# A change to a kernel

A Trainium2 kernel in raw Bass. Each change is traced through the code before it is run; then its result is given, and at the end why.

## The inputs

From the reference program:

~~~python
D_MODEL = 1024
BATCH = 1
SEQ = 2048
DEPTH = 1
D_MIX = D_MODEL
D_REC = D_MIX // 2
D_ATT = D_MIX - D_REC
N_LRU_BLOCKS = 8
LRU_BLOCK = D_REC // N_LRU_BLOCKS
LRU_C = 8.0
CONV_WIDTH = 4
HEAD_DIM = 64
N_HEADS = D_ATT // HEAD_DIM
DILATED_PATTERNS = ((128, 1), (512, 4), (2048, 16))
ROPE_THETA = 10000.0
NORM_EPS = 1e-6
NEG_INF = -1e30
D_IN_PROJ = 2 * D_REC + 4 * D_ATT
SPLIT_IDX = (D_REC, 2 * D_REC, 2 * D_REC + D_ATT, 2 * D_REC + 2 * D_ATT, 2 * D_REC + 3 * D_ATT)
DEPTH_2 = 2
GRID_W = 64
CTX_LEN = 256
BRANCH = 256
MIX_WIDTH = 4 * BRANCH
CONV_K = 3
ATT_HEADS = 4
ATT_KV_HEADS = 2
Q_BLOCK = 128
HG_HEADS = 4
HG_DK = BRANCH // HG_HEADS
HG_DV = BRANCH // HG_HEADS
HG_CHUNK = 64
FN_GROUPS = 4
FN_DIM = BRANCH // FN_GROUPS
EPS = 1e-6
IN_SPLITS = (256, 256, 256, 256,
             256, 128, 128, 256,
             256, 256, 256, 256, 256,
             256, 256)
IN_COLS = 3584
_drawn_inputs = setup_inputs
def setup_inputs(seed=0):
    out = dict(first_inputs(seed))
    for name, value in second_inputs(seed + 1).items():
        if name != "x":
            out[name + "_2"] = value
    return out
def setup_inputs(seed=0):
    import zlib
    import numpy as np
    out = dict(_drawn_inputs(seed))
    spreads = {}
    factors = {'conv_b': 3.954,
     'b_rg_a': 30.417,
     'b_rg_x': 8.0,
     'ctx_2': 8.0,
     'c_ctx_2': 8.0,
     'b_mod_2': 2.754,
     'q_norm_g_2': 8.0,
     'k_norm_g_2': 8.0,
     'hgrn_lb_2': 6.21,
     'hgrn_norm_g_2': 4.027}
    for name, (base, spread) in spreads.items():
        noise = np.random.default_rng([zlib.crc32(name.encode()), seed]).standard_normal(out[name].shape)
        drawn = base * np.exp(spread * noise) if base else spread * noise
        out[name] = __import__('jax').numpy.asarray(drawn.astype(out[name].dtype))
    for name, factor in factors.items():
        out[name] = (out[name] * factor).astype(out[name].dtype)
    return out
~~~

## The kernel

This version passes the check below. Parts that the changes do not touch are left out, as marked.

~~~python
from contextlib import ExitStack, contextmanager
import numpy as np
import concourse.bass as bass
from concourse import mybir
F32 = mybir.dt.float32
F32R = mybir.dt.float32r
I32 = mybir.dt.int32
ALU = mybir.AluOpType
ACT = mybir.ActivationFunctionType
AXX = mybir.AxisListType.X
P = 128
D = 1024
S = 2048
KT = D // P
NT = S // P
CH = 512
GC = 256
# ... lines 18 to 22 left out
HD = 64
# ... lines 24 to 28 left out
        self.h, self.base = handle, 0
    def at(self, n):
        return self.base + n
class Env:
    def __init__(self, nc, A):
        self.nc, self.A = nc, A
# ... lines 35 to 41 left out
    def sem(self, name):
        if name not in self.sems:
            if self.free:
                self.sems[name] = self.free.pop()
            else:
                self.made += 1
                self.sems[name] = Sem(self.stack.enter_context(self.nc.semaphore(f"{name}_{self.made}")))
        return self.sems[name]
# ... lines 50 to 53 left out
        before = set(self.sems)
        yield
        self.retire(*sorted(n for n in self.sems if n not in before and n not in LASTING))
    def sb(self, ctx, name, shape, dt=F32):
        self.n_names += 1
        return ctx.enter_context(self.nc.sbuf_tensor(f"{name}_{self.n_names}", shape, dt))
# ... lines 60 to 62 left out
    def banks(self, ctx, name, n):
        self.n_names += 1
        return [ctx.enter_context(self.nc.psum_tensor(f"{name}{i}_{self.n_names}", [P, CH], F32)) for i in range(n)]
    def load_groups(self, eng, upto):
        for g in range(self.loaded, min(upto, len(self.groups))):
            if g >= 2:
                eng.wait_ge(self.sem("w_used").h, g - 1)
            ap, c0 = self.groups[g]
            eng.dma_start(self.wring[:, g % 2, :, :],
                          ap[:, c0:c0 + GC].rearrange("(k p) c -> p k c", p=P)).then_inc(self.sem(f"w_loaded{g % 2}").h, 16)
        self.loaded = max(self.loaded, min(upto, len(self.groups)))
    def group_here(self, eng, g):
        eng.wait_ge(self.sem(f"w_loaded{g % 2}").h, 16 * (g // 2 + 1))
        return self.wring[:, g % 2, :, :]
class Link:
    def __init__(self, eng, sem):
        self.eng, self.sem, self.n = eng, sem, 0
    def __call__(self, ins):
        self.n += 1
        ins.then_inc(self.sem.h, 1)
# ... lines 83 to 89 stand in the diff
        ("norm_g_2", A["norm_g_2"], 16), ("conv_b", A["conv_b"], 4), ("b_rg_a", A["b_rg_a"], 4), ("b_rg_x", A["b_rg_x"], 4),
        ("lru_lambda", A["lru_lambda"], 4), ("conv_w", A["conv_w"], 16), ("norm_rec", A["norm_rec"], 4),
        ("norm_att", A["norm_att"], 4), ("b_ada", A["b_ada"], 24),
        ("b_mod_2", A["b_mod_2"], 48), ("conv_w_2", A["conv_w_2"], 12), ("hgrn_lb_2", A["hgrn_lb_2"], 8),
        ("hgrn_norm_g_2", A["hgrn_norm_g_2"], 4),
    ]
    place, tile, at = {}, 0, 0
    for name, _, n in rows:
        if at + n > P:
            tile, at = tile + 1, 0
        place[name] = (tile, at)
        at += n
    used = [max((p[1] + n) for (name, _, n), p in ((r, place[r[0]]) for r in rows) if p[0] == t) for t in range(tile + 1)]
# ... lines 103 to 110 stand in the diff
        ang = env.sb(ctx, "angle", [P, NT, 32])
        nn = env.sb(ctx, "turns", [P, NT, 32])
# ... lines 113 to 142 stand in the diff
            dve.memset(env.mhalf[:, :], -0.5)
            dve.memset(env.ones[:, :], 1.0).then_inc(env.sem("ones_set").h, 1)
            dve.wait_ge(ld.h, n_ld)
            dve.tensor_copy(env.levmask[:, :, :, :], levm[:, :, :, :])
            dve.tensor_copy(posf[:, :], posi[:, :]).then_inc(env.sem("pos_float").h, 1)
            dve.wait_ge(tr.h, 1)
            for t in range(nt):
                ins = dve.tensor_copy(env.vcols[:, t, 0:used[t]], ps[:, t * P:t * P + used[t]])
            ins.then_inc(ev.h, 1)
            dve.memset(env.eps[:, :], EPS)
            dve.wait_ge(ev.h, 1)
# ... lines 154 to 160 stand in the diff
            link(dve.tensor_scalar(nn[:, :, :], nn[:, :, :], -MAGIC, None, ALU.add))
            for part in TWO_PI_PARTS:
                link(dve.scalar_tensor_tensor(out=ang[:, :, :], in0=nn[:, :, :], scalar=-part, in1=ang[:, :, :],
# ... lines 164 to 169 left out
            for half in range(2):
                dve.tensor_copy(env.cosF[:, :, half, :], t1[:, :, :])
# ... lines 172 to 175 left out
            lam = env.cols("lru_lambda", 4)
# ... lines 177 to 182 left out
                link(dve.tensor_tensor(acc, acc, z2, ALU.mult))
                link(dve.tensor_scalar(acc, acc, 1.0 / n, None, ALU.add))
            link(dve.tensor_tensor(acc, acc, z, ALU.mult))
# ... lines 186 to 197 stand in the diff
            act.activation(env.sp[:, 0, :], env.sp[:, 4, :], ACT.Exp, scale=-1.0).then_inc(env.sem("lam_exp").h, 1)
            act.wait_ge(env.sem("lb_diff").h, 1)
            act.activation(env.lb[:, 0, :, :], env.lb[:, 2, :, :], ACT.Sigmoid).then_inc(env.sem("lb_done").h, 1)
            act.activation(env.lb[:, 1, :, :], env.lb[:, 2, :, :], ACT.Sigmoid, scale=-1.0).then_inc(env.sem("lb_done").h, 1)
# ... lines 202 to 275 stand in the diff
        for q in range(0, n, 4):
# ... lines 277 to 290 stand in the diff
        block = ctx.enter_context(nc.Block())
# ... lines 292 to 297 stand in the diff
            env.load_groups(sp, env.next_group + 2)
        @block.scalar
        def _(act):
            def evac(gi):
                g0, m, col, mod = groups[gi]
                for j in range(4):
                    k = 2 * j
                    act.wait_ge(tb.h, tb.at(8 * gi + k + 1))
                    act.activation(hT[:, k, col:col + m * P], ps[0][j % 2][:, 0:m * P], ACT.Identity,
                                   bias=mod[1][:, k:k + 1], scale=mod[0][:, k:k + 1]).then_inc(ev[0].h, 1)
            for i in range(len(tiles)):
                act.wait_ge(xl[i % RX].h, xl[i % RX].at(16 * (i // RX + 1)))
                if i >= 2:
                    act.wait_ge(sq.h, sq.at(i - 1))
                act.activation(junk[:, i % 2, :], x[:, i % RX, :], ACT.Square, accum_out=st[:, 0, i:i + 1]).then_inc(sq.h, 1)
# ... lines 313 to 316 left out
        def _(pool):
            for i in range(len(tiles)):
                pool.wait_ge(ms.h, ms.at(i + 1))
                pool.tensor_tensor(st[:, 2, i:i + 1], st[:, 1, i:i + 1], env.mhalf[:, :], ALU.pow).then_inc(rs.h, 1)
        @block.vector
        def _(dve):
            def evac(gi):
                g0, m, col, mod = groups[gi]
                for j in range(4):
                    k = 2 * j + 1
                    dve.wait_ge(tb.h, tb.at(8 * gi + k + 1))
                    dve.tensor_scalar(hT[:, k, col:col + m * P], ps[1][j % 2][:, 0:m * P], mod[0][:, k:k + 1],
                                      mod[1][:, k:k + 1], ALU.mult, ALU.add).then_inc(ev[1].h, 1)
            def mean(i):
                dve.wait_ge(sq.h, sq.at(i + 1))
                dve.tensor_scalar(st[:, 1, i:i + 1], st[:, 0, i:i + 1], 1.0 / D, EPS, ALU.mult, ALU.add).then_inc(ms.h, 1)
            mean(0)
            for i in range(len(tiles)):
# ... lines 335 to 337 left out
                dve.tensor_scalar(x[:, i % RX, :], x[:, i % RX, :], st[:, 2, i:i + 1], None, ALU.mult).then_inc(xn.h, 1)
# ... lines 339 to 345 left out
        def _(pe):
            for gi, (g0, m, col, mod) in enumerate(groups):
                pe.wait_ge(xn.h, xn.at(g0 + m))
                for k in range(KT):
                    n = 4 * gi + k // 2
                    if n >= 2:
                        pe.wait_ge(ev[k % 2].h, ev[k % 2].at(n - 1))
                    for j in range(m):
                        mm = pe.transpose(ps[k % 2][n % 2][:, j * P:(j + 1) * P],
                                          x[:, (g0 + j) % RX, k * P:(k + 1) * P], env.ident[:, :])
                    mm.then_inc(tb.h, 1)
# ... lines 357 to 361 left out
def stage_recurrent(env, hT, yaT, sumsq):
    nc, A = env.nc, env.A
# ... lines 364 to 369 left out
    with ExitStack() as ctx:
# ... lines 371 to 383 left out
        block = ctx.enter_context(nc.Block())
        @block.sync
        def _(sp):
            sp.wait_ge(env.sem("wg_zero").h, 1)
            for g, name in enumerate(("w_rg_a", "w_rg_x")):
                for b in range(8):
                    r = HD * (b % 2)
                    sp.dma_start(wg[r:r + HD, g, b // 2, r:r + HD], A[name][0, b, :, :]).then_inc(env.sem("wg_loaded").h, 16)
            env.load_groups(sp, g0 + 6)
# ... lines 393 to 437 left out
        def _(act):
            def take_x(c, q):
# ... lines 440 to 443 left out
                act.activation(xp[:, 3 + q * CH:3 + (q + 1) * CH], psx[n % 2][:, :], ACT.Copy).then_inc(xe.h, 1)
            def take_g(c, q):
# ... lines 446 to 449 left out
                act.activation(gs[:, c % 2, q * CH:(q + 1) * CH], psg[n % 2][:, :], ACT.Silu).then_inc(ge.h, 1)
# ... lines 451 to 453 left out
            for c in range(CT):
                if c >= 1:
                    act.wait_ge(ss.h, ss.at(c))
                for g, (dst, key) in enumerate(((rr, "b_rg_a"), (ii, "b_rg_x"))):
                    for q in range(NCH):
                        n = (2 * c + g) * NCH + q
                        act.wait_ge(gm.h, gm.at(n + 1))
                        act.activation(dst[:, q * CH:(q + 1) * CH], psr[n % 2][:, :], ACT.Sigmoid,
                                       bias=env.cols(key, 4)[:, c:c + 1]).then_inc(sg.h, 1)
# ... lines 463 to 478 left out
        def _(pool):
            pool.memset(wg[:, :, :, :], 0.0).then_inc(env.sem("wg_zero").h, 1)
            for c in range(CT):
                pool.wait_ge(sg.h, sg.at((2 * c + 2) * NCH))
                pool.wait_ge(cv.h, cv.at(c + 1))
                pool.tensor_tensor(ii[:, :], ii[:, :], xc[:, :], ALU.mult).then_inc(ix.h, 1)
        @block.vector
        def _(dve):
            link = Link(dve, env.sem("dve_chain"))
# ... lines 488 to 523 left out
def stage_qkvg(env, hT, QT, KTt, v_d, gb_d):
# ... lines 525 to 532 left out
    with ExitStack() as ctx:
# ... lines 534 to 537 left out
        ps = env.banks(ctx, "ps_proj", 4)
        pt = env.banks(ctx, "ps_qk", 2)
        block = ctx.enter_context(nc.Block())
        @block.sync
        def _(sp):
            env.load_groups(sp, g0 + 8)
            for i in range(NRO):
                sp.wait_ge(dv[i].h, dv[i].at(16 * (4 * NT // NRO)))
        @block.tensor
        def _(pe):
            def turn(b):
                st_n = 4 * (b + 1)
                pe.wait_ge(st.h, st.at(st_n))
                for pr in range(2):
                    n = 2 * b + pr
                    if n >= 2:
                        pe.wait_ge(tc.h, tc.at(n - 1))
                    for j in range(4):
                        mm = pe.transpose(pt[n % 2][:, j * P:(j + 1) * P], nat[:, (4 * b + j) % NRN, pr * P:(pr + 1) * P],
                                          env.ident[:, :])
                    mm.then_inc(tq.h, 1)
# ... lines 559 to 579 left out
        def _(act):
            def copy_turned(b):
                for pr in range(2):
# ... lines 583 to 586 left out
                    act.activation(dst, pt[n % 2][:, :], ACT.Copy, scale=-(HD ** -0.5) if g < 2 else 1.0).then_inc(tc.h, 1)
# ... lines 588 to 592 left out
            for u in range(4 * NT):
# ... lines 594 to 596 left out
                act.activation(vb[:, u % NRO, :], ps[u % 4][:, 0:GC], ACT.Copy if u < 2 * NT else ACT.Silu).then_inc(av.h, 1)
# ... lines 598 to 620 left out
        def _(pool):
            for r in range(4 * NT):
                pool.wait_ge(rd.h, rd.at(r + 1))
                if r >= NRN:
                    pool.wait_ge(tq.h, tq.at(2 * ((r - NRN) // 4) + 2))
                pool.tensor_tensor(nat[:, r % NRN, :], ta[:, r % 2, :], tb[:, r % 2, :], ALU.add).then_inc(st.h, 1)
# ... lines 627 to 631 left out
def stage_dilated(env, vspace, QT, KTt, v_d, res_d, mod_d):
# ... lines 633 to 655 left out
    with ExitStack() as ctx:
        V = vspace[:, :, :].rearrange("p (b x) s -> p b (x s)", b=2).rearrange("p b (t c) -> p b t c", c=H1 * HD)
        sc = env.sb(ctx, "scores", [P, 2, 4, 2 * P])
        pr = sc
# ... lines 660 to 666 left out
        ps = env.banks(ctx, "ps_score", 4)
        pt = env.banks(ctx, "ps_pt", 2)
        pv = env.banks(ctx, "ps_pv", 2)
        block = ctx.enter_context(nc.Block())
        @block.sync
        def _(sp):
# ... lines 673 to 699 left out
            for u in range(1, U, 2):
# ... lines 701 to 707 left out
                rows = res_d[p][q0:q0 + dil * (P - 1) + 1:dil, :]
# ... lines 709 to 716 left out
        def _(pe):
# ... lines 718 to 728 left out
            def turn(u):
                w = plan[u][5]
                pe.wait_ge(ex.h, ex.at(4 * (u + 1)))
                for b in range(2):
                    if u >= 1:
                        c = (tc0, tc1)[b]
                        pe.wait_ge(c.h, c.at(u))
                    for j in range(2):
                        for x in range(w):
                            mm = pe.transpose(pt[b][:, (j * w + x) * P:(j * w + x + 1) * P],
                                              pr[:, u % 2, 2 * b + j, x * P:(x + 1) * P], env.ident[:, :])
                    mm.then_inc(tm.h, 1)
# ... lines 741 to 779 left out
        def _(dve):
# ... lines 781 to 799 left out
            def keep(u):
# ... lines 801 to 803 left out
                row, got = mrow[:, y % 2, :], pv[u % 2][:, GC:2 * GC]
# ... lines 805 to 853 left out
def stage_output1(env, yaT, sumsq, res_d, gb_d, gate, h_d, gate_d, mod_d):
    nc, A = env.nc, env.A
# ... lines 856 to 859 left out
    ld = [env.sem(f"o_rows{i}") for i in range(NB)]
# ... lines 861 to 869 left out
    with ExitStack() as ctx:
# ... lines 871 to 894 left out
        block = ctx.enter_context(nc.Block())
        quad = lambda t: t.rearrange("p (a b) -> p a b", b=P)
        @block.sync
        def _(sp):
            def load_rows(t):
                if t >= NB:
                    sp.wait_ge(yb.h, yb.at(t - NB + 1))
                rows = slice(t * P, (t + 1) * P)
# ... lines 903 to 932 left out
        def _(pool):
# ... lines 934 to 937 left out
            for t in range(NT + 2):
                if t < NT:
# ... lines 940 to 944 left out
                    R = r[:, t % NB, :, :]
# ... lines 946 to 958 left out
        def _(pe):
            def turn(t):
                pe.wait_ge(yb.h, yb.at(t + 1))
                if t >= 1:
                    pe.wait_ge(tcl.h, tcl.at(t))
                for j in range(4):
                    mm = pe.transpose(pT[:, j * P:(j + 1) * P], ybn[:, t % 2, j * P:(j + 1) * P], env.ident[:, :])
                mm.then_inc(tm.h, 1)
            def part(v, x, banks, hi, lo, done):
                for half in range(2):
                    cols = slice(half * CH, (half + 1) * CH)
# ... lines 970 to 1052 left out
        def _(dve):
            link = Link(dve, env.sem("dve_chain"))
            def weigh(t):
# ... lines 1056 to 1067 left out
                for p in range(3):
                    rows = R[:, p, 0:o].rearrange("p (h e) -> p h e", e=HD)
                    ins = dve.tensor_tensor(rows, rows, s[:, 7 + p, :, None].to_broadcast([P, H1, HD]), ALU.mult)
                ins.then_inc(rm.h, 1)
            def modulation():
# ... lines 1073 to 1079 left out
                for l in range(2):
                    gain = env.vcols[:, gt, go + 8 * l:go + 8 * l + 8]
                    for v in range(2):
                        mods = env.mods[f"l{l}"]
# ... lines 1084 to 1095 left out
            for t in range(NT + 2):
                if 1 <= t < NT:
                    weigh(t)
                if t >= 2:
# ... lines 1100 to 1103 left out
                    for half in range(2):
                        sl = slice(half * CH, (half + 1) * CH)
# ... lines 1106 to 1133 left out
CTX = 256
W = S + CTX
WT = W // P
CHUNKS = [(q * CH, CH) for q in range(S // CH)] + [(S, CTX)]
class Split:
    def __init__(self, env, ctx, hT, jobs, KS, NB):
        self.KS, self.NB = KS, NB
        self.env, self.hT, self.jobs, self.g0 = env, hT, jobs, env.next_group
# ... lines 1142 to 1146 left out
        self.ps = env.banks(ctx, "ps_proj", 8)
# ... lines 1148 to 1152 left out
        self.first = [min(x for x, (g, _) in enumerate(self.chunks) if g == gg) * (KT // KS) for gg in range(len(jobs))]
# ... lines 1154 to 1160 left out
        env, KS, NB = self.env, self.KS, self.NB
# ... lines 1162 to 1184 left out
        env, KS, NB = self.env, self.KS, self.NB
# ... lines 1186 to 1211 left out
        env, KS, NB = self.env, self.KS, self.NB
# ... lines 1213 to 1243 left out
    def close(self):
        n, g = len(self.steps), len(self.jobs)
        for s_, c_ in ((self.fhs, n), (self.fls, n), (self.whs, 2 * g), (self.wls, 2 * g), (self.stp, n)):
            s_.base += c_
        for e, s_ in self.out.items():
            s_.base += sum(1 for gg, _ in self.chunks if self.jobs[gg][2] == e)
        self.env.next_group += g
# ... lines 1251 to 1254 left out
        block = ctx.enter_context(nc.Block())
# ... lines 1256 to 1264 left out
        def _(sp):
            env.load_groups(sp, proj.g0 + 3 + 1)
        @block.tensor
        def _(pe):
            proj.tensor(pe)
        @block.scalar
        def _(act):
            proj.scalar(act, take)
        @block.vector
        def _(dve):
            proj.vector(dve, None)
# ... lines 1276 to 1278 left out
def stage_hgrn_scan(env, layer, d, hT, qT, vN, oT, out_ctx):
    nc, A = env.nc, env.A
# ... lines 1281 to 1292 left out
    with ExitStack() as ctx:
# ... lines 1294 to 1306 left out
        block = ctx.enter_context(nc.Block())
# ... lines 1308 to 1310 left out
        def slots():
# ... lines 1312 to 1317 left out
        def _(sp):
            env.load_groups(sp, g + 1 + 1)
        @block.tensor
        def _(pe):
# ... lines 1322 to 1354 left out
            def turn(s, pr):
                n = steps[s][1]
                pe.wait_ge(up[pr].h, up[pr].at(ups(s + 1)))
                if s + 1 < NSTEP:
                    pe.wait_ge(sg[pr].h, sg[pr].at(2 * s + 4))
                for i in range(n):
                    mm = pe.transpose(pf[pr][:, i * P:(i + 1) * P], kb[:, s % 2, pr, i * P:(i + 1) * P], env.ident[:, :])
                mm.then_inc(tm[pr].h, 1)
# ... lines 1363 to 1411 left out
        def _(act):
# ... lines 1413 to 1420 left out
            def keep(s, pr, ph):
# ... lines 1422 to 1424 left out
                for h in range(2):
                    for b in range(P // (2 * x)):
                        rows = slice(2 * x * b + x * kh, 2 * x * b + x * kh + x)
# ... lines 1428 to 1478 left out
        def _(dve):
# ... lines 1480 to 1496 left out
            def keep(s, pr, ph):
                n = steps[s][1]
                x = 1 << max(ph - 1, 0)
                half = kh if ph == 0 else qh
# ... lines 1501 to 1551 left out
    for pr in range(2):
# ... lines 1553 to 1558 left out
def stage_hgrn_norm(env, layer, oT, zT, chunks):
    nc = env.nc
    units = [(pr, c) for pr in range(2) for c in chunks]
    sq, mm_, rt, rc, sd, yo = (env.sem(n) for n in ("o_squared", "o_mean", "o_root", "o_recip", "o_scaled", "o_gated"))
    with ExitStack() as ctx:
        o2 = env.sb(ctx, "o_sq", [P, 2, CH])
        rr = env.sb(ctx, "o_rms", [P, 2, CH])
        ps = env.banks(ctx, "ps_on", 2)
        block = ctx.enter_context(nc.Block())
# ... lines 1568 to 1584 left out
        def _(pe):
            for u, (pr, (c0, n)) in enumerate(units):
                pe.wait_ge(sq.h, sq.at(u + 1))
                if u >= 2:
                    pe.wait_ge(rt.h, rt.at(u - 1))
                pe.matmul(ps[u % 2][:, 0:n], env.headmean[:, :], o2[:, u % 2, 0:n], start=True, stop=True).then_inc(mm_.h, 1)
        @block.vector
        def _(dve):
            for u, (pr, (c0, n)) in enumerate(units):
                o = oT[:, pr, c0:c0 + n]
                dve.wait_ge(rt.h, rt.at(u + 1))
                dve.reciprocal(rr[:, u % 2, 0:n], rr[:, u % 2, 0:n]).then_inc(rc.h, 1)
                dve.wait_ge(rc.h, rc.at(u + 1))
                dve.scalar_tensor_tensor(out=o, in0=o, scalar=gains[:, 2 * layer + pr:2 * layer + pr + 1],
                                         in1=rr[:, u % 2, 0:n], op0=ALU.mult, op1=ALU.mult).then_inc(sd.h, 1)
        @block.gpsimd
        def _(pool):
            for u, (pr, (c0, n)) in enumerate(units):
                o = oT[:, pr, c0:c0 + n]
                pool.wait_ge(sd.h, sd.at(u + 1))
                pool.tensor_tensor(o, o, zT[:, pr, c0:c0 + n], ALU.mult).then_inc(yo.h, 1)
    for s_ in (sq, mm_, rt, rc, sd, yo):
        s_.base += len(units)
def stage_qkv2(env, layer, hT, q_d, room, spare, KA, KB, VN, qtiles):
    nc, A = env.nc, env.A
# ... lines 1610 to 1612 left out
    NQ, NK = 3, 4
# ... lines 1614 to 1617 left out
    with ExitStack() as ctx:
# ... lines 1619 to 1622 left out
        take, at = {}, 0
# ... lines 1624 to 1629 left out
        ps = env.banks(ctx, "ps_proj", 4)
        pt = env.banks(ctx, "ps_k", NK)
        block = ctx.enter_context(nc.Block())
        ld = env.sem("axial_loaded")
        @block.sync
        def _(sp):
            sp.dma_start(cs[:, :, :, :], A["k_axial"]).then_inc(ld.h, 16)
            sp.dma_start(gn[:, 0, :], A["q_norm_g_2"][layer:layer + 1, :].to_broadcast([P, HD])).then_inc(ld.h, 16)
            sp.dma_start(gn[:, 1, :], A["k_norm_g_2"][layer:layer + 1, :].to_broadcast([P, HD])).then_inc(ld.h, 16)
            env.load_groups(sp, g0 + 2)
            for t in range(qtiles):
                sp.wait_ge(st.h, st.at(t + 1))
                sp.dma_start(q_d[t * P:(t + 1) * P, :], qn[:, t % NQ, :]).then_inc(qs[t % NQ].h, 16)
            env.load_groups(sp, g0 + 2 + 1)
            for i in range(NQ):
                sp.wait_ge(qs[i].h, qs[i].at(16 * len(range(i, qtiles, NQ))))
        @block.tensor
        def _(pe):
            def turn(u):
                g, t, nh = units[u]
                if g == 0:
                    return
                pe.wait_ge(st.h, st.at(u + 1))
                if t >= NK:
                    pe.wait_ge(kl.h, kl.at(t - NK + 1))
                for kv in range(2):
                    mm = pe.transpose(pt[t % NK][:, kv * P:(kv + 1) * P], nat[:, t % NK, kv * P:(kv + 1) * P], env.ident[:, :])
                mm.then_inc(tq.h, 1)
# ... lines 1658 to 1676 left out
        def _(act):
# ... lines 1678 to 1690 left out
            one = env.ones[HD:HD + 1, None, :].to_broadcast([1, WT, P])
# ... lines 1692 to 1706 left out
            link = Link(dve, env.sem("dve_chain"))
# ... lines 1708 to 1778 left out
def stage_attend(env, hT, q_d, room, KA, KB, VN, aT, spare, with_ctx, zchunks):
# ... lines 1780 to 1783 left out
    G = len(groups)
    slots = [(g, j) for g, (_, _, nk) in enumerate(groups) for j in range(nk)]
    N = len(slots)
    first = [slots.index((g, 0)) for g in range(G)] + [N]
# ... lines 1788 to 1803 left out
        at = [1 + x * (nk - 3) // n for x in range(n)]
        here = [x for x in range(n) if at[x] == j]
        return here[:1], here[1:]
    sums = [2 * sum(1 for _, j in slots[:s + 1] if j >= 1) for s in range(N)]
# ... lines 1808 to 1810 left out
    pa, dn, rc = env.sem("sum_pool"), env.sem("sum_mm"), env.sem("sum_recip")
    oc, og, ow = env.sem("att_copied"), env.sem("att_gated"), env.sem("att_weighted")
    zm, ze = env.sem("az_mm"), env.sem("az_out")
    with ExitStack() as ctx:
# ... lines 1815 to 1825 left out
        def pair(name):
            env.n_names += 1
            return ctx.enter_context(nc.psum_tensor(f"{name}_{env.n_names}", [P, 2, CH], F32))
# ... lines 1829 to 1832 left out
        block = ctx.enter_context(nc.Block())
# ... lines 1834 to 1836 left out
        def _(sp):
            for n in range(2 * G):
                if n >= 1:
                    sp.wait_ge(qt.h, qt.at(n))
                tile = groups[n // 2][0] // P + n % 2
                sp.dma_start(qd[:, :], q_d[tile * P:(tile + 1) * P, :]).then_inc(ql.h, 16)
                if n == 0:
                    env.load_groups(sp, g0 + 1 + 1)
# ... lines 1845 to 1967 left out
        def _(act):
# ... lines 1969 to 1974 left out
            def row(g, t):
# ... lines 1976 to 2087 left out
def stage_fourier(env, hT, uT, yT, with_ctx, zt_d):
    nc, A = env.nc, env.A
# ... lines 2090 to 2102 left out
    with ExitStack() as ctx:
# ... lines 2104 to 2110 left out
        ps = env.banks(ctx, "ps_in", 2)
        pa = env.banks(ctx, "ps_ch", 2)
        pb = env.banks(ctx, "ps_t1", 2)
        pc = env.banks(ctx, "ps_t2", 2)
        block = ctx.enter_context(nc.Block())
# ... lines 2116 to 2140 left out
        def _(pe):
# ... lines 2142 to 2172 left out
            half = len(units) // 2
# ... lines 2174 to 2212 left out
        def _(act):
# ... lines 2214 to 2221 left out
            def channels_out(b):
# ... lines 2223 to 2225 left out
                act.activation(ch_view(b, 0), pa[0][:, 0:3 * P].rearrange("p (s c) -> p s c", s=3), ACT.Copy).then_inc(a_ev.h, 1)
            half = len(units) // 2
# ... lines 2228 to 2231 left out
            for b in range(NB):
# ... lines 2233 to 2240 left out
                act.activation(z[:, b % 2, :], pb[b % 2][:, :], ACT.Copy).then_inc(b_ev.h, 1)
# ... lines 2242 to 2247 left out
        def _(dve):
# ... lines 2249 to 2254 left out
            for q in range(NB // 4):
                dve.wait_ge(c_mm.h, c_mm.at(4 * (q + 1)))
                for m in range(2):
                    y = yT[:, m, 0:S].rearrange("p (b a) -> p a b", a=NB)[:, 4 * q:4 * q + 4, :]
                    dve.tensor_tensor(y, y, pc[m][:, :].rearrange("p (a b) -> p a b", b=P), ALU.mult).then_inc(c_ev.h, 1)
            if with_ctx:
# ... lines 2261 to 2264 left out
                for m in range(2):
                    dve.tensor_tensor(yT[:, m, S:W], yT[:, m, S:W], pc[m][:, 0:CTX], ALU.mult).then_inc(c_ev.h, 1)
# ... lines 2267 to 2277 left out
def stage_conv(env, layer, hT, yT, with_ctx):
    nc = env.nc
    chunks = CHUNKS if with_ctx else CHUNKS[:-1]
    N = len(chunks)
    gt = env.sem("conv_gated")
    w3 = env.cols("conv_w_2", 12)
    with ExitStack() as ctx:
        edge = env.sb(ctx, "left_edges", [P, 2, N])
        tmp = env.sb(ctx, "taps", [P, 2, CH])
# ... lines 2287 to 2289 left out
        block = ctx.enter_context(nc.Block())
        @block.sync
        def _(sp):
            env.load_groups(sp, proj.g0 + 4)
        @block.tensor
        def _(pe):
            proj.tensor(pe)
        @block.scalar
        def _(act):
            def take(act, g, chunk, banks):
                c0, n = chunk
                x = chunks.index(chunk)
                if g == 3 and x >= 1:
                    act.wait_ge(gt.h, gt.at(x))
                for m, bank in enumerate(banks):
                    if g == 0:
                        ins = act.activation(yT[:, m, c0:c0 + n], bank[:, 0:n], ACT.Copy)
                    else:
                        ins = act.activation(zb[:, m, 0:n], bank[:, 0:n], ACT.Silu)
                return ins
            proj.scalar(act, take)
        @block.gpsimd
        def _(pool):
            for x, (c0, n) in enumerate(chunks):
                pool.wait_ge(act_out.h, act_out.at(N + x + 1))
                pool.wait_ge(dve_out.h, dve_out.at(N + x + 1))
                y = yT[:, :, c0:c0 + n]
                pool.tensor_tensor(y, y, zb[:, :, 0:n], ALU.mult).then_inc(gt.h, 1)
        @block.vector
        def _(dve):
            link = Link(dve, env.sem("dve_chain"))
# ... lines 2321 to 2357 left out
def stage_output2(env, yT, w_ap, pieces, final):
    nc, A = env.nc, env.A
    tiles = [(src, dst, t, col0 + t * P, gi) for gi, (src, dst, n, col0, _) in enumerate(pieces) for t in range(n)]
# ... lines 2361 to 2367 left out
    with ExitStack() as ctx:
# ... lines 2369 to 2379 left out
        ps = [env.banks(ctx, f"ps_o{i}", 2) for i in range(2)]
        block = ctx.enter_context(nc.Block())
        @block.sync
        def _(sp):
# ... lines 2384 to 2392 left out
            for i, (_, _, _, _, gd_) in enumerate(pieces):
                sp.dma_start(g_[:, i, :], gd_.to_broadcast([P, D])).then_inc(gl.h, 16)
            if final:
                sp.dma_start(fg[:, :], A["final_g_2"].rearrange("(a d) -> a d", a=1).to_broadcast([P, D])).then_inc(gl.h, 16)
# ... lines 2397 to 2410 left out
        def _(pe):
            for i, (src, dst, t, col, gi) in enumerate(tiles):
# ... lines 2413 to 2415 left out
                for half in range(2):
                    sl = slice(half * CH, (half + 1) * CH)
# ... lines 2418 to 2425 left out
        def _(dve):
            link = Link(dve, env.sem("dve_chain"))
# ... lines 2428 to 2439 left out
            dve.wait_ge(gl.h, gl.at(16 * (len(pieces) + (1 if final else 0))))
            for i, (src, dst, t, col, gi) in enumerate(tiles):
# ... lines 2442 to 2446 left out
                for half in range(2):
                    sl = slice(half * CH, (half + 1) * CH)
# ... lines 2449 to 2453 left out
                if final:
                    dve.wait_ge(sq.h, sq.at(i + 1))
                    dve.tensor_scalar(st[:, 1, i:i + 1], st[:, 0, i:i + 1], 1.0 / D, EPS, ALU.mult, ALU.add).then_inc(ms.h, 1)
# ... lines 2457 to 2461 left out
        def _(act):
            def high(i):
# ... lines 2464 to 2466 left out
                act.activation(yh[:, i % 2, :, :], yT[:, :, col:col + P], ACT.Copy).then_inc(yhs.h, 1)
            high(0)
            for k in range(KT):
                act.wait_ge(wl[k % 4].h, wl[k % 4].at(16 * (k // 4 + 1 + (k % 4 in (2, 3)))))
                act.activation(whi[:, k, :], raw[:, k % 4, :], ACT.Copy).then_inc(whs.h, 1)
# ... lines 2472 to 2481 left out
            def _(pool):
                for i in range(NTI):
                    pool.wait_ge(ms.h, ms.at(i + 1))
                    pool.tensor_tensor(st[:, 2, i:i + 1], st[:, 1, i:i + 1], env.mhalf[:, :], ALU.pow).then_inc(pw.h, 1)
# ... lines 2486 to 2501 left out
def program(nc, A, upto=99, layers=(0, 1), skip1=False):
    env = Env(nc, A)
    env.next_group = 0
    with env.stack:
        top = env.stack
        env.cols = lambda key, n: env.vcols[:, env.place[key][0], env.place[key][1]:env.place[key][1] + n]
        env.ident = env.sb(top, "ident", [P, P])
        env.vcols = env.sb(top, "vcols", [P, 2, P])
        env.ones = env.sb(top, "ones", [P, P])
        env.mhalf = env.sb(top, "minus_half", [P, 1])
        env.levmask = env.sb(top, "level_masks", [P, 2, 6, P // 2], mybir.dt.uint8)
        env.headmean = env.sb(top, "head_mean", [P, P])
        env.eps = env.sb(top, "eps", [P, 1])
        env.lb = env.sb(top, "lower_bounds", [P, 3, 2, 2])
        env.csilu = env.sb(top, "c_silu", [P, 24])
        env.wring = env.sb(top, "weight_ring", [P, 2, KT, GC])
        env.mods = {t: env.sb(top, f"mod_{t}", [P, 2, 2, KT]) for t in ("one", "l0", "l1")}
        v_d = nc.dram_tensor("v_rows", [S, H1 * HD], F32, kind="Internal").ap()
        gb_d = nc.dram_tensor("gb_rows", [S, H1 * HD], F32, kind="Internal").ap()
        mod_d = nc.dram_tensor("mod_rows", [4, 2 * 3 * KT, P], F32, kind="Internal").ap()
        res_d = [nc.dram_tensor(f"res{p}", [S, RW], F32, kind="Internal").ap() for p in range(3)]
        gate_d = [[nc.dram_tensor(f"gate{l}{v}", [1, D], F32, kind="Internal").ap() for v in range(2)] for l in range(2)]
        h_d = A["out"] if upto == 1 else nc.dram_tensor("h_rows", [S, D], F32, kind="Internal").ap()
# ... lines 2525 to 2527 left out
        with ExitStack() as one:
            env.mask1 = env.sb(one, "mask1", [P, 2 * P])
            env.invf = env.sb(one, "inv_freq", [P, 32])
            env.sp = env.sb(one, "softplus", [P, 5, 4])
            env.nsp = env.sb(one, "decay_scale", [P, 4])
            gate = env.sb(one, "gate1", [P, D])
            yaT = env.sb(one, "ya_t", [P, CT, S])
            sumsq = env.sb(one, "ya_sumsq", [P, NT])
            with ExitStack() as pr:
                hT = env.sb(pr, "h_t", [P, KT, S])
                with ExitStack() as tables:
                    env.cosF = env.sb(tables, "cos", [P, NT, 2, 32])
# ... lines 2540 to 2550 stand in the diff
                        KTt = env.sb(qk, "k_t", [P, 4, S])
                        stage_qkvg(env, hT, QT, KTt, v_d, gb_d)
                        stage_dilated(env, hT, QT, KTt, v_d, res_d, mod_d)
            with env.stage():
                stage_output1(env, yaT, sumsq, res_d, gb_d, gate, h_d, gate_d, mod_d)
# ... lines 2556 to 2560 left out
        zt_d = nc.dram_tensor("t2_rows", [P, 16, 2 * GC], F32, kind="Internal").ap()
        q_d = nc.dram_tensor("q_rows", [W, 4 * P], F32, kind="Internal").ap()
        h1_d = nc.dram_tensor("h1_rows", [S, D], F32, kind="Internal").ap()
        c1_d = nc.dram_tensor("c1_rows", [CTX, D], F32, kind="Internal").ap()
        rows = [(h_d, A["ctx_2"][0]), (h1_d, c1_d)]
        for l in layers:
            tag = f"l{l}"
            h_in, c_in = rows[l]
            with ExitStack() as lay:
                env.y_at = nc.sbuf_base
                yT = env.sb(lay, "y_t", [P, KT, W])
                feat = ExitStack()
                hT = env.sb(feat, "h_t", [P, KT, W])
                m = env.mods[tag]
# ... lines 2575 to 2577 left out
                vN = yT[:, 2:4, :].rearrange("p a (t c) -> p (a t) c", c=GC)
                with env.stage():
                    stage_norm(env, hT, [(h_in, NT, 0, (m[:, 0, 0, :], m[:, 0, 1, :])),
                                         (c_in, CTX // P, S, (m[:, 1, 0, :], m[:, 1, 1, :]))])
                with env.stage():
                    stage_hgrn_in(env, hT, yT[:, 0:2, :], vN, yT[:, 6:8, :], chunks)
                for d in range(2):
                    with env.stage():
                        stage_hgrn_scan(env, l, d, hT, yT[:, 0:2, :], vN, yT[:, 4:6, :], with_ctx)
# ... lines 2587 to 2595 left out
                pieces = [(h_in, A["out"] if l == 1 else h1_d, NT, 0, gate_d[l][0])]
# ... lines 2597 to 2600 left out
def constants():
    i = np.arange(P)
    ident = np.eye(P, dtype=np.float32)
    mask1 = np.zeros((P, 2 * P), np.float32)
    mask1[:, :P][i[None, :] < i[:, None]] = BIG
    mask1[:, P:][i[None, :] > i[:, None]] = BIG
    invf = (np.float32(10000.0) ** (-np.arange(32, dtype=np.float32) / np.float32(32))).astype(np.float32)[None]
# ... lines 2608 to 2623 left out
    two = lambda m: np.kron(np.eye(2), m)
# ... lines 2625 to 2636 left out
    pc = 2 * np.pi * np.outer(tc, tc) / CTX
# ... lines 2638 to 2645 left out
def kernel(**inputs):
# ... lines 2647 to 2651 left out
    arrays, A = {}, {}
    for name, value in given.items():
        a = np.ascontiguousarray(value)
        arrays[f"in_{name}_dram"] = a
        A[name] = nc.dram_tensor(f"in_{name}_dram", a.shape, mybir.dt.from_np(a.dtype), kind="ExternalInput").ap()
    A["out"] = nc.dram_tensor("out_dram", (S, D), F32, kind="ExternalOutput").ap()
# ... lines 2658 to 2660 left out
~~~

## The check

Each version is built for the chip and then run in the instruction-level simulator with its race detector on. The run must end, and the outputs must be finite and agree with the reference within bounds. A version can fail by a data race, a semaphore race, a deadlock, NaN or inf, wrong values, a read of memory that it has not written, or a refusal by the build. The simulator fills memory that was never written with NaN and refuses most reads of bytes that still belong to an earlier tile.

## Change 1, to the kernel above

~~~diff
--- before.py
+++ after.py
@@ -83,7 +83,7 @@
         self.eng.wait_ge(self.sem.h, self.sem.at(self.n))
     def close(self):
         self.sem.base += self.n
-def stage_vectors(env, slots):
+def stage_first(env, slots, gate, x):
     nc, A = env.nc, env.A
     rows = [
         ("c", A["c"], 8), ("c_2", A["c_2"], 8), ("c_ctx_2", A["c_ctx_2"], 8), ("norm_pre", A["norm_pre"], 8),
@@ -103,8 +103,17 @@
     env.place = place
     nt = tile + 1
     assert nt == 2
+    NCV = 24
+    assert [place[n] for n in ("c", "c_2", "c_ctx_2")] == [(0, 0), (0, 8), (0, 16)]
     ld, tr, ev = env.sem("vec_loaded"), env.sem("vec_turned"), env.sem("vec_copied")
+    cld, ct, pr = env.sem("c_loaded"), env.sem("c_turned"), env.sem("pos_read")
+    mwu, rc, bd, tn = env.sem("mod_w_used"), env.sem("mod_row"), env.sem("gate_row"), env.sem("mod_turned")
+    order = (4, 5, 0, 1, 2, 3)
     with ExitStack() as ctx:
+        row = env.sb(ctx, "mod_rows", [P, 4, MC])
+        brow = env.sb(ctx, "gate_bias", [P, D])
+        mul = env.sb(ctx, "gate_gain", [P, D])
+        tmp = env.sb(ctx, "mod_tmp", [P, 16])
         vr = env.sb(ctx, "vrows", [P, nt, P])
         posi = env.sb(ctx, "pos_int", [NT, P], I32)
         posf = env.sb(ctx, "pos_rows", [NT, P])
@@ -113,30 +122,67 @@
         t1 = env.sb(ctx, "rest", [P, NT, 32])
         pc = env.sb(ctx, "pos_cols", [P, NT])
         levm = env.sb(ctx, "level_masks_in", [P, 2, 6, P // 2])
-        ps, ps2 = env.banks(ctx, "ps_vec", 2)
+        ps = env.banks(ctx, "ps_vec", 1)[0]
+        pm = env.banks(ctx, "ps_mod", MG)
+        pt = env.banks(ctx, "ps_cols", 1)[0]
+        ps2 = pm[3]
         block = ctx.enter_context(nc.Block())
-        consts = [(env.ident, A["k_ident"]), (env.mask1, A["k_mask1"]), (env.invf, A["k_invf"].to_broadcast([P, 32])),
+        consts = [(env.mask1, A["k_mask1"]), (env.invf, A["k_invf"].to_broadcast([P, 32])),
                   (levm, A["k_levmask"]), (env.headmean, A["k_headmean"])]
         @block.sync
         def _(sp):
+            sp.dma_start(env.ident[:, :], A["k_ident"]).then_inc(cld.h, 16)
             for name, ap, n in rows:
                 t, r = place[name]
                 names = "abcd"[:len(ap.shape)]
                 flat = ap if len(ap.shape) == 1 else ap.rearrange(f"{' '.join(names)} -> ({' '.join(names)})")
-                sp.dma_start(vr[r:r + n, t, :], flat.rearrange("(r c) -> r c", c=P)).then_inc(ld.h, 16)
+                sp.dma_start(vr[r:r + n, t, :], flat.rearrange("(r c) -> r c", c=P))\
+                  .then_inc((cld if t == 0 and r < NCV else ld).h, 16)
             sp.dma_start(posi[:, :], A["positions"].rearrange("a (t p) -> (a t) p", p=P)).then_inc(ld.h, 16)
             for dst, src in consts:
                 sp.dma_start(dst[(slice(None),) * len(dst.shape)], src).then_inc(ld.h, 16)
-            load_mod_groups(env, sp, 0, slots)
-        n_ld = 16 * (len(rows) + 1 + len(consts))
+            load_mod_groups(env, sp, 0, slots, order)
+            sp.dma_start(brow[:, :], A["b_ada"][:, 2 * D:].to_broadcast([P, D])).then_inc(bd.h, 16)
+            sp.dma_start(mul[:, :], A["norm_post"].to_broadcast([P, D])).then_inc(bd.h, 16)
+            for i in range(XR):
+                sp.dma_start(x[:, i, :], A["x"][0, i * P:(i + 1) * P, :]).then_inc(env.sem(f"x_loaded{i}").h, 16)
+            env.load_groups(sp, env.next_group + 2)
+        n_ld = 16 * (len(rows) - 3 + 1 + len(consts))
         @block.tensor
         def _(pe):
+            pe.wait_ge(cld.h, 64)
+            pe.transpose(pt[:, 16:16 + NCV], vr[0:NCV, 0, :], env.ident[0:NCV, 0:NCV]).then_inc(ct.h, 1)
             pe.wait_ge(ld.h, n_ld)
             for t in range(nt):
                 mm = pe.transpose(ps[:, t * P:t * P + used[t]], vr[0:used[t], t, :], env.ident[0:used[t], 0:used[t]])
             mm.then_inc(tr.h, 1)
             pe.wait_ge(env.sem("pos_float").h, 1)
             pe.transpose(ps2[:, 0:NT], posf[:, :], env.ident[0:NT, 0:NT]).then_inc(tr.h, 1)
+            def turn(g):
+                pe.wait_ge(rc.h, 2 * g + 2)
+                for m in range(4):
+                    r = HD * (m // 2)
+                    mm = pe.transpose(pt[:, 4 * g + m:4 * g + m + 1], row[r:r + 1, g, m * P:(m + 1) * P],
+                                      env.ident[r:r + 1, r:r + 1])
+                mm.then_inc(tn.h, 1)
+            pe.wait_ge(env.sem("csilu").h, 1)
+            for g in order:
+                pe.wait_ge(env.sem(f"mod_w{g}").h, 32)
+                if g == 3:
+                    pe.wait_ge(pr.h, 1)
+                for k in range(KT):
+                    if g >= 4:
+                        mm = pe.matmul(pm[g][:, :], env.csilu[:, k:k + 1].to_broadcast([P, P]), slots[g][:, k, :],
+                                       start=(k == 0), stop=(k == KT - 1))
+                    else:
+                        for h in range(2):
+                            mm = pe.matmul(pm[g][HD * h:HD * (h + 1), h * GC:(h + 1) * GC],
+                                           env.csilu[:, k:k + 1].to_broadcast([P, HD]), slots[g][:, k, h * GC:(h + 1) * GC],
+                                           start=(k == 0), stop=(k == KT - 1))
+                mm.then_inc(mwu.h, 1)
+                if 1 <= g <= 3:
+                    turn(g - 1)
+            turn(3)
         @block.vector
         def _(dve):
             link = Link(dve, env.sem("dve_chain"))
@@ -154,7 +200,8 @@
             lbc = env.cols("hgrn_lb_2", 8).rearrange("p (d l m) -> p d l m", d=2, l=2)
             dve.tensor_tensor(env.lb[:, 2, :, :], lbc[:, :, 1, :], lbc[:, :, 0, :], ALU.subtract).then_inc(env.sem("lb_diff").h, 1)
             dve.wait_ge(tr.h, 2)
-            link(dve.tensor_copy(pc[:, :], ps2[:, 0:NT]))
+            dve.tensor_copy(pc[:, :], ps2[:, 0:NT]).then_inc(pr.h, 1)
+            dve.wait_ge(pr.h, 1)
             link(dve.tensor_tensor(ang[:, :, :], pc[:, :, None].to_broadcast([P, NT, 32]),
                                    env.invf[:, None, :].to_broadcast([P, NT, 32]), ALU.mult))
             link(dve.tensor_scalar(nn[:, :, :], ang[:, :, :], 1.0 / (2 * np.pi), MAGIC, ALU.mult, ALU.add))
@@ -186,12 +233,24 @@
             link(dve.tensor_scalar(z, lam, -1.0, 0.0, ALU.mult, ALU.max))
             link(dve.scalar_tensor_tensor(out=acc, in0=acc, scalar=2.0, in1=z, op0=ALU.mult, op1=ALU.add))
             link(dve.tensor_scalar(env.nsp[:, :], acc, -8.0, None, ALU.mult))
+            dve.wait_ge(bd.h, 32)
+            for h in range(2):
+                sl = slice(h * MC, (h + 1) * MC)
+                dve.wait_ge(mwu.h, 1 + h)
+                link(dve.tensor_tensor(gate[:, sl], pm[4 + h][:, :], brow[:, sl], ALU.add))
+                link(dve.tensor_tensor(gate[:, sl], gate[:, sl], mul[:, sl], ALU.mult))
+            dve.wait_ge(tn.h, 4)
+            link(dve.tensor_tensor(tmp[:, :], pt[:, 0:16], env.cols("b_ada", 24)[:, 0:16], ALU.add))
+            link(dve.tensor_copy(env.mods["one"][:, 0, 1, :], tmp[:, 0:8]))
+            link(dve.scalar_tensor_tensor(out=env.mods["one"][:, 0, 0, :], in0=tmp[:, 8:16], scalar=1.0,
+                                          in1=env.cols("norm_pre", 8), op0=ALU.add, op1=ALU.mult))
             link.close()
         @block.scalar
         def _(act):
-            load_mod_groups(env, act, 1, slots)
+            load_mod_groups(env, act, 1, slots, order)
+            act.wait_ge(ct.h, 1)
+            act.activation(env.csilu[:, :], pt[:, 16:16 + NCV], ACT.Silu).then_inc(env.sem("csilu").h, 1)
             act.wait_ge(ev.h, 1)
-            act.activation(env.csilu[:, :], env.vcols[:, place["c"][0], 0:24], ACT.Silu).then_inc(env.sem("csilu").h, 1)
             lam = env.cols("lru_lambda", 4)
             act.activation(env.sp[:, 4, :], lam, ACT.Abs).then_inc(env.sem("act_chain").h, 1)
             act.wait_ge(env.sem("act_chain").h, 1)
@@ -202,74 +261,28 @@
             act.wait_ge(env.sem("angle_ready").h, 1)
             act.activation(t1[:, :, :], t1[:, :, :], ACT.Sin).then_inc(env.sem("sines").h, 1)
             act.activation(ang[:, :, :], ang[:, :, :], ACT.Sin).then_inc(env.sem("sines").h, 1)
+            for n, g in enumerate(order):
+                if g < 4:
+                    act.wait_ge(mwu.h, n + 1)
+                    for h in range(2):
+                        act.activation(row[HD * h:HD * h + 1, g, h * GC:(h + 1) * GC],
+                                       pm[g][HD * h:HD * h + 1, h * GC:(h + 1) * GC], ACT.Copy).then_inc(rc.h, 1)
         env.sem("act_chain").base += 1
+    mwu.base, rc.base, bd.base, tn.base = MG, 8, 32, 4
+    for g in range(MG):
+        env.sem(f"mod_w{g}").base = 32
 MAGIC = 12582912.0
 PI_F = 3.1415925
 TWO_PI_PARTS = (6.28125, float(np.float32(0.0019350051879882812)), float(2 * np.pi - 6.28125 - 0.0019350051879882812))
 MC = 512
 MG = 3 * D // MC
-def load_mod_groups(env, eng, half, slots):
+XR = 8
+def load_mod_groups(env, eng, half, slots, order):
     ks = slice(half * KT // 2, (half + 1) * KT // 2)
-    for g in range(MG):
+    for g in order:
         eng.dma_start(slots[g][:, ks, :], env.A["w_ada"][0][:, g * MC:(g + 1) * MC].rearrange("(k p) c -> p k c", p=P)[:, ks, :])\
            .then_inc(env.sem(f"mod_w{g}").h, 16)
-def stage_mod(env, slots, gate):
-    nc, A = env.nc, env.A
-    used, rc, bd, tn = env.sem("mod_w_used"), env.sem("mod_row"), env.sem("gate_row"), env.sem("mod_turned")
-    with ExitStack() as ctx:
-        row = env.sb(ctx, "mod_rows", [1, 4, MC])
-        brow = env.sb(ctx, "gate_bias", [P, D])
-        mul = env.sb(ctx, "gate_gain", [P, D])
-        tmp = env.sb(ctx, "mod_tmp", [P, 16])
-        ps = env.banks(ctx, "ps_mod", MG)
-        pt = env.banks(ctx, "ps_cols", 1)[0]
-        block = ctx.enter_context(nc.Block())
-        @block.sync
-        def _(sp):
-            sp.dma_start(brow[:, :], A["b_ada"][:, 2 * D:].to_broadcast([P, D])).then_inc(bd.h, 16)
-            sp.dma_start(mul[:, :], A["norm_post"].to_broadcast([P, D])).then_inc(bd.h, 16)
-            env.load_groups(sp, env.next_group + 2)
-        @block.tensor
-        def _(pe):
-            def turn(g):
-                pe.wait_ge(rc.h, g + 1)
-                for m in range(4):
-                    mm = pe.transpose(pt[:, 4 * g + m:4 * g + m + 1], row[:, g, m * P:(m + 1) * P], env.ident[0:1, 0:1])
-                mm.then_inc(tn.h, 1)
-            pe.wait_ge(env.sem("csilu").h, 1)
-            for g in range(MG):
-                pe.wait_ge(env.sem(f"mod_w{g}").h, 32)
-                for k in range(KT):
-                    mm = pe.matmul(ps[g][:, :], env.csilu[:, k:k + 1].to_broadcast([P, P]), slots[g][:, k, :],
-                                   start=(k == 0), stop=(k == KT - 1))
-                mm.then_inc(used.h, 1)
-                if 1 <= g <= 4:
-                    turn(g - 1)
-        @block.scalar
-        def _(act):
-            for g in range(4):
-                act.wait_ge(used.h, g + 1)
-                act.activation(row[:, g, :], ps[g][0:1, :], ACT.Copy).then_inc(rc.h, 1)
-        @block.vector
-        def _(dve):
-            link = Link(dve, env.sem("dve_chain"))
-            dve.wait_ge(env.sem("vec_copied").h, 1)
-            dve.wait_ge(bd.h, 32)
-            dve.wait_ge(tn.h, 4)
-            link(dve.tensor_tensor(tmp[:, :], pt[:, 0:16], env.cols("b_ada", 24)[:, 0:16], ALU.add))
-            link(dve.tensor_copy(env.mods["one"][:, 0, 1, :], tmp[:, 0:8]))
-            link(dve.scalar_tensor_tensor(out=env.mods["one"][:, 0, 0, :], in0=tmp[:, 8:16], scalar=1.0,
-                                          in1=env.cols("norm_pre", 8), op0=ALU.add, op1=ALU.mult))
-            for h in range(2):
-                sl = slice(h * MC, (h + 1) * MC)
-                dve.wait_ge(used.h, 5 + h)
-                link(dve.tensor_tensor(gate[:, sl], ps[4 + h][:, :], brow[:, sl], ALU.add))
-                link(dve.tensor_tensor(gate[:, sl], gate[:, sl], mul[:, sl], ALU.mult))
-            link.close()
-    used.base, rc.base, bd.base, tn.base = MG, 4, 32, 4
-    for g in range(MG):
-        env.sem(f"mod_w{g}").base = 32
-def stage_norm(env, hT, pieces):
+def stage_norm(env, hT, pieces, rows=None):
     nc = env.nc
     tiles, groups = [], []
     for src, n, col0, mod in pieces:
@@ -277,14 +290,14 @@
             m = min(4, n - q)
             groups.append((len(tiles), m, col0 + q * P, mod))
             tiles += [(src, q + j) for j in range(m)]
-    RX = 8
+    RX = XR
     xl = [env.sem(f"x_loaded{i}") for i in range(RX)]
     sq, ms, rs, xn, tb = env.sem("x_squared"), env.sem("x_mean"), env.sem("x_rstd"), env.sem("x_normed"), env.sem("x_turned")
     ev = [env.sem("turn_copied_act"), env.sem("turn_copied_dve")]
     last_of = {g0 + m - 1: gi for gi, (g0, m, _, _) in enumerate(groups)}
     group_of = [gi for gi, (_, m, _, _) in enumerate(groups) for _ in range(m)]
     with ExitStack() as ctx:
-        x = env.sb(ctx, "x_rows", [P, RX, D])
+        x = rows if rows is not None else env.sb(ctx, "x_rows", [P, RX, D])
         junk = env.sb(ctx, "x_junk", [P, 2, D])
         st = env.sb(ctx, "x_stat", [P, 3, len(tiles)])
         ps = [env.banks(ctx, "ps_turn_a", 2), env.banks(ctx, "ps_turn_d", 2)]
@@ -292,6 +305,8 @@
         @block.sync
         def _(sp):
             for i, (src, t) in enumerate(tiles):
+                if i < RX and rows is not None:
+                    continue
                 if i >= RX:
                     sp.wait_ge(tb.h, tb.at(8 * group_of[i - RX] + 8))
                 sp.dma_start(x[:, i % RX, :], src[t * P:(t + 1) * P, :]).then_inc(xl[i % RX].h, 16)
@@ -2540,11 +2555,13 @@
                     env.sinF = env.sb(tables, "sin", [P, NT, 2, 32])
                     slots = [hT[:, :, i * MC:(i + 1) * MC] for i in range(4)]
                     slots += [yaT[:, 2 * i:2 * i + 2, :].rearrange("p a (b c) -> p (a b) c", c=MC) for i in range(2)]
-                    stage_vectors(env, slots)
-                    stage_mod(env, slots, gate)
+                    first = ExitStack()
+                    x_rows = env.sb(first, "x_rows", [P, XR, D])
+                    stage_first(env, slots, gate, x_rows)
                     env.retire("gate_row", "mod_row", "mod_turned", "mod_w_used", *(f"mod_w{g}" for g in range(MG)))
                     m = env.mods["one"]
-                    stage_norm(env, hT, [(A["x"][0], NT, 0, (m[:, 0, 0, :], m[:, 0, 1, :]))])
+                    stage_norm(env, hT, [(A["x"][0], NT, 0, (m[:, 0, 0, :], m[:, 0, 1, :]))], x_rows)
+                    first.close()
                     stage_recurrent(env, hT, yaT, sumsq)
                     with ExitStack() as qk:
                         QT = env.sb(qk, "q_t", [P, 4, S])
~~~

### Trace

1. Hunks in order.
 - `stage_vectors` becomes `stage_first(env, slots, gate, x)`.
 - New semaphores `cld, ct, pr`, with `mwu, rc, bd, tn` moved in, and `order = (4, 5, 0, 1, 2, 3)`.
 - New SBUF in this stage: `row` [P,4,512], `brow`, `mul`, `tmp`.
 - PSUM: `ps` is one bank, `pm` six, `pt` one, and `ps2 = pm[3]`.
 - SP: `ident` and three vector loads go to `cld`; the mod weights follow `order`; bias and gain, eight x rows and two weight groups follow.
 - PE: early transpose of 24 rows into `pt[:, 16:40]`, then the mod matmuls, split over two partition halves for g<4, and `turn`.
 - DVE: the `pr` increment, then the gate and modulation work at the end.
 - ACT: `csilu` from `pt`, and row evacuation at the end.
 - `stage_mod` is removed; `stage_norm` takes `rows`; the program allocates `x_rows` over both stages.

2. Space. PSUM is 1+6+1 = 8 banks, exactly the eight that exist. In SBUF the large terms are `hT` 64 KiB, `yaT` 32, `x_rows` 32, `wring` 16, cos and sin 8, `gate` 4, stage buffers about 27 and small tables about 6. That is about 189 KiB, against about 208 usable. In `stage_norm` the stage buffers give way to 8 KiB of `junk` plus statistics. Both fit.

3. First loads. Does `cld` reach 64 for the right bytes? `ident` gives 16. Rows with `t == 0 and r < NCV` are at 0, 8 and 16, as the assert says, giving 48. So `pe.wait_ge(cld.h, 64)` needs all four full. The other rows go to `ld`, with three fewer in `n_ld`, and `consts` has four entries after `ident` left it. The row sizes fill tile 0 to 112 and tile 1 to 72, so `nt == 2`. PE later reads all of `vr` after both waits. Closed.

4. `csilu`. PE writes `pt[:, 16:40]`, ct=1. ACT waits ct, reads it, writes `env.csilu` and increments `csilu`. PE waits `csilu` before any mod matmul and before `turn`, so the ACT read of bank `pt` cannot overlap the later PE writes there. The in-stage consumer of `csilu` is PE. The order c, c_2, c_ctx_2 over 24 columns matches the old `vcols[:, 0, 0:24]`. Closed.

5. `ps2 = pm[3]`. PE writes columns 0:16 after `pos_float`. DVE waits `tr` 2, copies with `.then_inc(pr.h, 1)`, then waits `pr` before reading `pc`. PE waits `pr` at g==3 before overwriting the bank. The first matmuls there have `start=True`, so old bits and data do not matter.

6. Mod groups. PE order: g=4 gives mwu=1, g=5 gives 2, g=0 gives 3, g=3 gives 6. DVE waits 1 and 2 for `pm[4]` and `pm[5]`. ACT at n=2, g=0 waits 3; at n=5, g=3 waits 6. Each increment sits on the last matmul, and the Trainium skill says matmuls complete in program order, so both halves are complete. Each `mod_w{g}` gets 16 from SP and 16 from ACT, and PE waits for 32, so partial completions cannot satisfy it.

7. Do two open accumulation groups in one bank clear each other? For g<4, h=0 writes partitions 0:64, columns 0:256; h=1 writes 64:128, columns 256:512. Both use `start=(k == 0)`. The Trainium skill's PSUM page gives the zero region as bank times written quadrants, so h=0 clears quadrants 0 and 1 and h=1 clears 2 and 3. The groups are disjoint. K=128 for both, so they are column tiles of the same rows, which may share a bank. M=64 at output partition 64 is a permitted column start. The sums survive.

8. Row evacuation. ACT copies partition 0, columns 0:256, and partition 64, columns 256:512, each giving rc+1. `turn(g)` waits 2g+2: 2, 4, 6, 8. It reads m=0,1 from partition 0, columns 0:256, and m=2,3 with r=64 from columns 256:512. Those are exactly the bytes written; the other partitions of `row` are never read. The input and `env.ident[r:r+1, r:r+1]` both start at partition 64, and that identity element is 1. Output column 4g+m covers 0 to 15 once each. tn reaches 4, and DVE then reads `pt[:, 0:16]`.

9. Row tiles. m=1 works from row group 0 and m=2 from row group 64, K=1 each, both writing bank `pt` with no wait between. Is that a conflict? The Trainium skill warns that different row tiles may not access one PSUM bank at the same time, with an error measured from four columns and wrong sums at one or two. Here each output is one column, at a different address, and nothing accumulates. No printed line separates the two in time beyond PE queue order. The outputs name disjoint words, so there is no overlap of bytes, and completion in program order covers the increment. The hazard stays open as a possible bank conflict; whether it is reported depends on how row tiles are modelled, which no printed line settles.

10. Deadlock. ACT runs: weight issues, ct, ev, lambda and sine work, then evacuation. PE's first need of late ACT work is `turn(0)`, after g=1. ACT by then needs DVE up to `angle_ready`, which needs `tr` 2, issued before any mod matmul. DVE's gate waits need g=4 and 5, which of ACT's compute need only `csilu`, given before ACT waits on `ev`. DVE's `pr` comes before any mwu wait. No cycle.

11. DVE tail. `dve.wait_ge(bd.h, 32)` covers both the bias and the gain DMA. `link` waits after each operation, so `gate` is written before it is read by the multiply, and `tmp` before both its readers. `b_ada` lies in tile 0, copied to `vcols` with `ev` waited on by DVE. `pm[4+h]` carries all 128 partitions, as the gate needs.

12. x rows. `stage_first` loads slots 0 to 7, 16 each on `x_loaded{i}`. `stage_norm` skips i<8 and waits `16 * (i // RX + 1)`: 16 for i=0..7, 32 for i=8..15. Slot 0's second load waits for tb 8, after its first rows were read, so increments do not mix. `x_rows` outlives both stages until `first.close()`. Weight slots in `hT` have been consumed by PE before that block ends. `load_groups` moves from one removed block to one place, and `self.loaded` prevents a second issue.

13. Bases. `rc.base` is 8 for eight increments, mwu 6, bd 32, tn 4, matching the counts. The retired names keep those values. Callers of `stage_norm` without `rows` still allocate their own buffer and load every tile.

14. Weighing. No certain fault was found. The split accumulation is closed by the quadrant-wise clear. The riskiest new access is the `turn` pair from partitions 0 and 64 into `pt`; its bytes are disjoint and its completion is ordered by PE queue order. A pass is the forecast, with a bank conflict there the main alternative.

Verdict before the run: it passes the check (chance of passing: 68 in 100).

### Result

The version failed with a data race.

~~~text
PsumBankConflict: PSUM bank conflict (core 0): PE WRITE(ps_cols0_39) and the earlier PE WRITE(ps_cols0_39) both use PSUM bank 7, partitions 0-31, and nothing orders them: the earlier instruction is PE instruction #54 and engine PE is only synchronized with PE instructions through #36. PSUM collision: two Tensor Engine matmuls from different row tiles (stationary operands at SBUF partitions 0 and 64, tiling mode 32x128) write the same PSUM bank quadrant (partitions 0-127 and 0-127) without ordering. The PE array runs different row tiles of one tiling mode concurrently; on trn2 this is NRT error 1004 (PSUM_COLLISION) at 4 or more fp32 columns per matmul and silently wrong sums at 1-2 columns.
Prior Instruction I-157 :  PE Matmult out=[dt.float32@ps_cols0_39_set+1:[[512, 128], [1, 1]]] in=[dt.float32@ident_1_set:[[128, 1], [1, 1]], dt.float32@mod_rows_25_set+128:[[2048, 1], [1, 128]]] start_tensor_calc=True stop_tensor_calc=True is_transpose=True tile_size=(32, 128) tile_position=(0, 0) 
Current Instruction I-158 :  PE Matmult out=[dt.float32@ps_cols0_39_set+2:[[512, 128], [1, 1]]] in=[dt.float32@ident_1_set+8256:[[128, 1], [1, 1]], dt.float32@mod_rows_25_set+131328:[[2048, 1], [1, 128]]] start_tensor_calc=True stop_tensor_calc=True is_transpose=True tile_size=(32, 128) tile_position=(64, 0) 
~~~

## Trying a fix

Step 9 found this. I-157 is `turn(0)` m=1 (row tile 0, `ps_cols0_39` column 1); I-158 is m=2 (row tile 64, column 2). PE needs a completion wait at each change of tile, also from m=3 back to the next turn's m=0.

~~~diff
--- before.py
+++ after.py
@@ -161,9 +161,12 @@
             def turn(g):
                 pe.wait_ge(rc.h, 2 * g + 2)
-                for m in range(4):
-                    r = HD * (m // 2)
-                    mm = pe.transpose(pt[:, 4 * g + m:4 * g + m + 1], row[r:r + 1, g, m * P:(m + 1) * P],
-                                      env.ident[r:r + 1, r:r + 1])
-                mm.then_inc(tn.h, 1)
+                for h in range(2):
+                    r = HD * h
+                    if g + h >= 1:
+                        pe.wait_ge(tn.h, 2 * g + h)
+                    for m in range(2 * h, 2 * h + 2):
+                        mm = pe.transpose(pt[:, 4 * g + m:4 * g + m + 1], row[r:r + 1, g, m * P:(m + 1) * P],
+                                          env.ident[r:r + 1, r:r + 1])
+                    mm.then_inc(tn.h, 1)
             pe.wait_ge(env.sem("csilu").h, 1)
             for g in order:
@@ -240,5 +243,5 @@
                 link(dve.tensor_tensor(gate[:, sl], pm[4 + h][:, :], brow[:, sl], ALU.add))
                 link(dve.tensor_tensor(gate[:, sl], gate[:, sl], mul[:, sl], ALU.mult))
-            dve.wait_ge(tn.h, 4)
+            dve.wait_ge(tn.h, 8)
             link(dve.tensor_tensor(tmp[:, :], pt[:, 0:16], env.cols("b_ada", 24)[:, 0:16], ALU.add))
             link(dve.tensor_copy(env.mods["one"][:, 0, 1, :], tmp[:, 0:8]))
@@ -269,5 +272,5 @@
                                        pm[g][HD * h:HD * h + 1, h * GC:(h + 1) * GC], ACT.Copy).then_inc(rc.h, 1)
         env.sem("act_chain").base += 1
-    mwu.base, rc.base, bd.base, tn.base = MG, 8, 32, 4
+    mwu.base, rc.base, bd.base, tn.base = MG, 8, 32, 8
     for g in range(MG):
         env.sem(f"mod_w{g}").base = 32
~~~

Each pair of transposes now increments `tn` on its last one, and PE waits for that count before it changes row tile, within a turn and between turns. Four turns give 8, which DVE's wait and the base both match. PE waits only on increments it has already issued, so no cycle appears. The first fault stopped the run early, so a later one, in `stage_norm` or the reused semaphores, may still be hidden. Chance of passing: 87 in 100.

The patched version passed the check.

The pass confirms that the patched version orders the row tiles; it was not run on a chip. It cures the fault by waiting for completion, and keeps the split matmuls and both source partitions. It gives up any overlap of the two row tiles' transposes. No run tested the waits between turns alone. Sending the partition-64 columns to bank `ps`, once `ev` shows it was read, would be another place to mend; DVE would then have to read its columns from both banks, and no run tried it.

## Why change 1 failed

The rule is in the message and in the Trainium skill's PSUM page: different row tiles may not access one PSUM bank at the same time, and software must order them. Before the change `row` was `[1, 4, MC]` and the identity slice `env.ident[0:1, 0:1]`, so every `turn` transpose had row position 0. A chip is exposed too: the skill page reports silently wrong sums at 1-2 columns for such writes.

The trace in hindsight. Step 9 found the pair and cited the rule, then left it "open as a possible bank conflict", saying "whether it is reported depends on how row tiles are modelled". Disjoint words and queue order were given weight, though the rule goes by bank and quadrant and leaves the ordering to software. `for m in range(4)` with no wait between m=1 and m=2 already decided it. Step 14 then wrote "No certain fault was found" and "its completion is ordered by PE queue order"; ordered completion does not stop two row tiles from running at once.

Step 3's row totals are right: tile 0 holds 8+8+8+8+16+4+4+4+4+16+4+4+24 = 112 and tile 1 holds 48+12+8+4 = 72, so `nt == 2` stands. Step 8 holds for the bytes, the matching start partitions and the identity element; the row tiles were left to step 9. Step 7's column-tile reasoning holds; the patched version keeps that split.

To carry over. When a change moves the operands of successive transposes or matmuls to different start partitions (0 and 64 here), check whether they write one PSUM bank and quadrant with no wait between: PE queue order and disjoint columns do not separate row tiles.
